# Finer-grained start of the projection stage: first activation group loaded and normalised tile by tile, first weight chunks split earlier

A Trainium2 kernel in raw Bass, reviewed for correctness before it was run.

## The reference

~~~python
import jax
import jax.numpy as jnp
from jax import lax
import numpy as np
D_MODEL = 1024
BATCH = 1
SEQ = 1024
DEPTH = 1
DEC_BATCH = 1
DEC_SEQ = 64
PAST_LEN = 128
CHUNK = 64
EPS = 1e-6
A_HEADS = 8
A_HEAD_DIM = 64
A_WIDTH = A_HEADS * A_HEAD_DIM
BAND_CHUNKS = 8
BAND_PAST = BAND_CHUNKS * CHUNK
BAND_LEN = BAND_PAST + CHUNK
REL_CLIP = 128
MASK_VALUE = -1e30
R_HEADS = 4
R_KEY_DIM = 128
R_VAL_DIM = 128
R_QK_WIDTH = R_HEADS * R_KEY_DIM
R_V_WIDTH = R_HEADS * R_VAL_DIM
ROPE_BASE = 10000.0
P_HEADS = 8
P_KEYS = 128
P_EXPERTS = P_KEYS * P_KEYS
P_QUERY_DIM = 256
P_HALF = P_QUERY_DIM // 2
P_TOPK = 16
P_TOKEN_BLOCK = 128
IN_SIZES = (A_WIDTH, A_WIDTH, A_WIDTH, R_QK_WIDTH, R_QK_WIDTH, R_V_WIDTH, R_V_WIDTH, D_MODEL, D_MODEL)
IN_WIDTH = sum(IN_SIZES)
kernel_name = "streaming_band_attn_retention_peer"
def rms_norm(x, g):
    xf = x.astype(jnp.float32)
    y = xf * lax.rsqrt(jnp.mean(xf * xf, axis=-1, keepdims=True) + EPS)
    return (y * g.astype(jnp.float32)).astype(x.dtype)
def rotary(x, pos):
    half = x.shape[-1] // 2
    inv = ROPE_BASE ** (-jnp.arange(half, dtype=jnp.float32) / half)
    ang = pos.astype(jnp.float32)[:, None] * inv[None, :]
    cos = jnp.cos(ang)[None, :, None, :]
    sin = jnp.sin(ang)[None, :, None, :]
    xf = x.astype(jnp.float32)
    x1, x2 = xf[..., :half], xf[..., half:]
    return jnp.concatenate([x1 * cos - x2 * sin, x1 * sin + x2 * cos], axis=-1).astype(x.dtype)
def mixer_inputs(h, pos, w_in, q_norm_g, k_norm_g):
    B, T, _ = h.shape
    z = h @ w_in
    offs = [int(o) for o in np.cumsum(IN_SIZES)[:-1]]
    qa, ka, va, qr, kr, vr, gr, gate_a, gate_r = jnp.split(z, offs, axis=-1)
    qa = rms_norm(qa.reshape(B, T, A_HEADS, A_HEAD_DIM), q_norm_g)
    ka = rms_norm(ka.reshape(B, T, A_HEADS, A_HEAD_DIM), k_norm_g)
    va = va.reshape(B, T, A_HEADS, A_HEAD_DIM)
    qr = rotary(qr.reshape(B, T, R_HEADS, R_KEY_DIM), pos)
    kr = rotary(kr.reshape(B, T, R_HEADS, R_KEY_DIM), pos) * (R_KEY_DIM ** -0.5)
    vr = vr.reshape(B, T, R_HEADS, R_VAL_DIM)
    return qa, ka, va, qr, kr, vr, gr, gate_a, gate_r
def band_attention(q, k, v, qpos, kpos, kvalid, rel_bias):
    s = jnp.einsum('bqhd,bkhd->bhqk', q, k).astype(jnp.float32) * (A_HEAD_DIM ** -0.5)
    rel = jnp.clip(qpos[:, None] - kpos[None, :], -REL_CLIP, REL_CLIP) + REL_CLIP
    s = s + rel_bias.astype(jnp.float32)[:, rel]
    s = jnp.where(kvalid[None, None, None, :], s, MASK_VALUE)
    p = jax.nn.softmax(s, axis=-1).astype(v.dtype)
    return jnp.einsum('bhqk,bkhd->bqhd', p, v)
def attention_prompt(q, k, v, rel_bias):
    B, S, H, Dh = q.shape
    nc = S // CHUNK
    kp = jnp.pad(k, ((0, 0), (BAND_PAST, 0), (0, 0), (0, 0)))
    vp = jnp.pad(v, ((0, 0), (BAND_PAST, 0), (0, 0), (0, 0)))
    qc = q.reshape(B, nc, CHUNK, H, Dh).swapaxes(0, 1)
    local_q = jnp.arange(CHUNK)
    local_k = jnp.arange(BAND_LEN) - BAND_PAST
    def one_chunk(args):
        c, qb = args
        start = c * CHUNK
        kb = lax.dynamic_slice_in_dim(kp, start, BAND_LEN, axis=1)
        vb = lax.dynamic_slice_in_dim(vp, start, BAND_LEN, axis=1)
        kvalid = (start + local_k) >= 0
        return band_attention(qb, kb, vb, local_q, local_k, kvalid, rel_bias)
    out = lax.map(one_chunk, (jnp.arange(nc), qc))
    return out.swapaxes(0, 1).reshape(B, S, H, Dh)
def retention_block(q, k, v, state):
    L = q.shape[1]
    dt = q.dtype
    log_gamma = jnp.log1p(-(2.0 ** (-5.0 - jnp.arange(R_HEADS, dtype=jnp.float32))))
    idx = jnp.arange(L, dtype=jnp.float32)
    diff = idx[:, None] - idx[None, :]
    decay = jnp.where(diff >= 0, jnp.exp(log_gamma[:, None, None] * jnp.maximum(diff, 0.0)), 0.0)
    inner = jnp.einsum('blhd,bmhd->bhlm', q, k) * decay.astype(dt)[None]
    o = jnp.einsum('bhlm,bmhe->blhe', inner, v)
    q_decay = jnp.exp(log_gamma[None, :] * (idx[:, None] + 1.0)).astype(dt)
    o = o + jnp.einsum('blhd,bhde->blhe', q, state) * q_decay[None, :, :, None]
    k_decay = jnp.exp(log_gamma[None, :] * (L - 1.0 - idx)[:, None]).astype(dt)
    state_decay = jnp.exp(log_gamma * L).astype(dt)
    new_state = state * state_decay[None, :, None, None] + jnp.einsum('blhd,lh,blhe->bhde', k, k_decay, v)
    return o, new_state
def retention_prompt(q, k, v):
    B, S, H, dk = q.shape
    nc = S // CHUNK
    def to_chunks(a):
        return a.reshape(B, nc, CHUNK, H, a.shape[-1]).swapaxes(0, 1)
    s0 = jnp.zeros((B, H, dk, v.shape[-1]), q.dtype)
    def step(s, qkv):
        o, s_new = retention_block(qkv[0], qkv[1], qkv[2], s)
        return s_new, o
    s_fin, o = lax.scan(step, s0, (to_chunks(q), to_chunks(k), to_chunks(v)))
    return o.swapaxes(0, 1).reshape(B, S, H, v.shape[-1]), s_fin
def peer(h, w_query, sub_keys, expert_u, expert_v):
    n = h.shape[0]
    nb = -(-n // P_TOKEN_BLOCK)
    hp = jnp.pad(h, ((0, nb * P_TOKEN_BLOCK - n), (0, 0))).reshape(nb, P_TOKEN_BLOCK, D_MODEL)
    def one_block(hb):
        t = hb.shape[0]
        qry = (hb @ w_query).reshape(t, P_HEADS, 2, P_HALF)
        s = jnp.einsum('thcd,hckd->thck', qry, sub_keys).astype(jnp.float32)
        top_s, top_i = lax.top_k(s, P_TOPK)
        cand_s = (top_s[:, :, 0, :, None] + top_s[:, :, 1, None, :]).reshape(t, P_HEADS, P_TOPK * P_TOPK)
        cand_i = (top_i[:, :, 0, :, None] * P_KEYS + top_i[:, :, 1, None, :]).reshape(t, P_HEADS, P_TOPK * P_TOPK)
        best_s, best_pos = lax.top_k(cand_s, P_TOPK)
        expert = jnp.take_along_axis(cand_i, best_pos, axis=-1)
        gate = jax.nn.softmax(best_s, axis=-1)
        a = jnp.einsum('td,thkd->thk', hb, expert_u[expert]).astype(jnp.float32)
        act = (jax.nn.gelu(a, approximate=False) * gate).astype(hb.dtype)
        return jnp.einsum('thk,thkd->td', act, expert_v[expert])
    out = lax.map(one_block, hp)
    return out.reshape(nb * P_TOKEN_BLOCK, D_MODEL)[:n]
def layer_forward(x, pos, attend, retain, p):
    (mix_g, w_in, q_g, k_g, rel_b, r_g, w_ba, w_br, w_o, ffn_g, w_q, s_keys, e_u, e_v) = p
    B, T, _ = x.shape
    h = rms_norm(x, mix_g)
    qa, ka, va, qr, kr, vr, gr, gate_a, gate_r = mixer_inputs(h, pos, w_in, q_g, k_g)
    oa, k_new, v_new = attend(qa, ka, va, rel_b)
    orr, s_new = retain(qr, kr, vr)
    branch_a = oa.reshape(B, T, A_WIDTH) @ w_ba
    branch_r = (rms_norm(orr, r_g).reshape(B, T, R_V_WIDTH) * jax.nn.silu(gr)) @ w_br
    merged = jax.nn.sigmoid(gate_a) * branch_a + jax.nn.sigmoid(gate_r) * branch_r
    x = x + merged @ w_o
    h2 = rms_norm(x, ffn_g).reshape(B * T, D_MODEL)
    x = x + peer(h2, w_q, s_keys, e_u, e_v).reshape(B, T, D_MODEL)
    return x, k_new, v_new, s_new
def setup_inputs(seed: int = 0) -> dict:
    key = jax.random.key(seed)
    ks = jax.random.split(key, 20)
    f32 = jnp.float32
    def nrm(k, shape, scale):
        return jax.random.normal(k, shape, f32) * scale
    rows = min(BAND_PAST, PAST_LEN)
    return {
        "x_prompt": nrm(ks[0], (BATCH, SEQ, D_MODEL), 1.0),
        "x_sample": nrm(ks[1], (DEC_BATCH, DEC_SEQ, D_MODEL), 1.0),
        "cache_attn_k": nrm(ks[2], (DEPTH, DEC_BATCH, rows, A_HEADS, A_HEAD_DIM), 1.0),
        "cache_attn_v": nrm(ks[3], (DEPTH, DEC_BATCH, rows, A_HEADS, A_HEAD_DIM), 1.0),
        "state_retention": nrm(ks[4], (DEPTH, DEC_BATCH, R_HEADS, R_KEY_DIM, R_VAL_DIM), 0.5),
        "mix_norm_g": 1.0 + nrm(ks[5], (DEPTH, D_MODEL), 0.02),
        "w_in": nrm(ks[6], (DEPTH, D_MODEL, IN_WIDTH), D_MODEL ** -0.5),
        "attn_q_norm_g": 1.0 + nrm(ks[7], (DEPTH, A_HEAD_DIM), 0.02),
        "attn_k_norm_g": 1.0 + nrm(ks[8], (DEPTH, A_HEAD_DIM), 0.02),
        "attn_rel_bias": nrm(ks[9], (DEPTH, A_HEADS, 2 * REL_CLIP + 1), 0.1),
        "ret_out_norm_g": 1.0 + nrm(ks[10], (DEPTH, R_HEADS, R_VAL_DIM), 0.02),
        "w_branch_attn": nrm(ks[11], (DEPTH, A_WIDTH, D_MODEL), A_WIDTH ** -0.5),
        "w_branch_ret": nrm(ks[12], (DEPTH, R_V_WIDTH, D_MODEL), R_V_WIDTH ** -0.5),
        "w_out": nrm(ks[13], (DEPTH, D_MODEL, D_MODEL), D_MODEL ** -0.5),
        "ffn_norm_g": 1.0 + nrm(ks[14], (DEPTH, D_MODEL), 0.02),
        "peer_w_query": nrm(ks[15], (DEPTH, D_MODEL, P_HEADS * P_QUERY_DIM), D_MODEL ** -0.5),
        "peer_sub_keys": nrm(ks[16], (DEPTH, P_HEADS, 2, P_KEYS, P_HALF), P_HALF ** -0.5),
        "peer_expert_u": nrm(ks[17], (DEPTH, P_EXPERTS, D_MODEL), D_MODEL ** -0.5),
        "peer_expert_v": nrm(ks[18], (DEPTH, P_EXPERTS, D_MODEL), P_HEADS ** -0.5),
    }
def reference(x_prompt, x_sample, cache_attn_k, cache_attn_v, state_retention,
              mix_norm_g, w_in, attn_q_norm_g, attn_k_norm_g, attn_rel_bias, ret_out_norm_g,
              w_branch_attn, w_branch_ret, w_out, ffn_norm_g, peer_w_query, peer_sub_keys,
              peer_expert_u, peer_expert_v):
    S = x_prompt.shape[1]
    T = x_sample.shape[1]
    pos_p = jnp.arange(S)
    pos_s = PAST_LEN + jnp.arange(T)
    keep_p = min(BAND_PAST, S)
    y_p, y_s = x_prompt, x_sample
    kp_l, vp_l, sp_l, ks_l, vs_l, ss_l = [], [], [], [], [], []
    for l in range(DEPTH):
        p = (mix_norm_g[l], w_in[l], attn_q_norm_g[l], attn_k_norm_g[l], attn_rel_bias[l],
             ret_out_norm_g[l], w_branch_attn[l], w_branch_ret[l], w_out[l], ffn_norm_g[l],
             peer_w_query[l], peer_sub_keys[l], peer_expert_u[l], peer_expert_v[l])
        def attend_prompt(q, k, v, rel_b):
            o = attention_prompt(q, k, v, rel_b)
            return o, k[:, S - keep_p:], v[:, S - keep_p:]
        def retain_prompt(q, k, v):
            return retention_prompt(q, k, v)
        ck, cv, cs = cache_attn_k[l], cache_attn_v[l], state_retention[l]
        def attend_sample(q, k, v, rel_b, ck=ck, cv=cv):
            r = ck.shape[1]
            kk = jnp.concatenate([ck, k], axis=1)
            vv = jnp.concatenate([cv, v], axis=1)
            qpos = jnp.arange(T)
            kpos = jnp.concatenate([jnp.arange(r) - r, jnp.arange(T)])
            kvalid = jnp.ones((r + T,), dtype=bool)
            return band_attention(q, kk, vv, qpos, kpos, kvalid, rel_b), k, v
        def retain_sample(q, k, v, cs=cs):
            return retention_block(q, k, v, cs)
        y_p, kp, vp, sp = layer_forward(y_p, pos_p, attend_prompt, retain_prompt, p)
        y_s, kn, vn, sn = layer_forward(y_s, pos_s, attend_sample, retain_sample, p)
        kp_l.append(kp); vp_l.append(vp); sp_l.append(sp)
        ks_l.append(kn); vs_l.append(vn); ss_l.append(sn)
    return (y_p, y_s, jnp.stack(kp_l), jnp.stack(vp_l), jnp.stack(sp_l),
            jnp.stack(ks_l), jnp.stack(vs_l), jnp.stack(ss_l))
_drawn_inputs = setup_inputs
def setup_inputs(seed=0):
    import zlib
    import numpy as np
    out = dict(_drawn_inputs(seed))
    spreads = {}
    factors = {'attn_q_norm_g': 8.0,
     'attn_k_norm_g': 2.981,
     'attn_rel_bias': 3.928,
     'ret_out_norm_g': 3.522,
     'cache_attn_k': 8.0,
     'cache_attn_v': 8.0,
     'ffn_norm_g': 3.274}
    for name, (base, spread) in spreads.items():
        noise = np.random.default_rng([zlib.crc32(name.encode()), seed]).standard_normal(out[name].shape)
        drawn = base * np.exp(spread * noise) if base else spread * noise
        out[name] = jnp.asarray(drawn.astype(out[name].dtype))
    for name, factor in factors.items():
        out[name] = (out[name] * factor).astype(out[name].dtype)
    return out
~~~

## The kernel before

This version passed the check below.

Parts that the change does not touch are left out, as marked.

~~~python
import math
from contextlib import ExitStack
import numpy as np
import concourse.bass as bass
from concourse import mybir
F32 = mybir.dt.float32
BF16 = mybir.dt.bfloat16
F32R = mybir.dt.float32r
U32 = mybir.dt.uint32
ALU = mybir.AluOpType
ACT = mybir.ActivationFunctionType
AX = mybir.AxisListType
P = 128
D = 1024
KD = D // P
SEQ, DEC, PAST = 1024, 64, 128
NP = SEQ // P
NT = NP + 1
TOK = SEQ + DEC
TPAD = NT * P
EPS = 1e-6
AH, AD = 8, 64
AW = AH * AD
BAND = 512
BT = BAND // P
CLIP = 128
MASK = -1e30
RH, RD = 4, 128
RW = RH * RD
ZW = 3 * AW + 4 * RW + 2 * D
O_A, O_R, O_G = 0, 3 * AW, 3 * AW + 4 * RW
KSCALE = float(RD) ** -0.5
PH, PK, TOPK = 8, 128, 16
HC = 2 * PH
SLOTS = PH * TOPK
LOWEST = -3.0e38
CHUNK = 64
NS = 3
N0 = NS * P
HS = 64
S0 = N0 + HS
TD = TOK - S0
NTD = TD // P
def at(start, size):
    return slice(start, start + size) if isinstance(start, int) else bass.ds(start, size)
def after(eng, sem, value):
    if not isinstance(value, int) or value > 0:
        eng.wait_ge(sem, value)
def across(row, parts=P):
    return bass.AP(row.tensor, row.offset, [[0, parts]] + [list(x) for x in row.ap])
class Stage:
    def __init__(self, nc, name):
        self.nc, self.name, self.ctx, self.sems = nc, name, ExitStack(), []
    def __enter__(self):
        self.ctx.__enter__()
        return self
    def __exit__(self, *e):
        self.ctx.__exit__(*e)
        self.nc.clear_and_free_semaphores(self.sems)
        self.nc.all_engine_barrier()
    def sb(self, name, shape, dt=F32):
        return self.ctx.enter_context(self.nc.sbuf_tensor(f"{self.name}_{name}", shape, dt))
    def pb(self, name, shape):
        return self.ctx.enter_context(self.nc.psum_tensor(f"{self.name}_{name}", shape, F32))
    def sem(self, name):
        self.sems.append(self.nc.alloc_semaphore(name=f"{self.name}_{name}"))
        return self.sems[-1]
    def block(self):
        return self.ctx.enter_context(self.nc.Block())
def project(nc, d):
    NB = ZW // 512
    GR = 3
    GN = NT // GR
    with Stage(nc, "prj") as s:
        x = s.sb("x", [P, 2, GN, D])
        gain = s.sb("gain", [P, D])
        ident = s.sb("ident", [P, P])
        half = s.sb("half", [P, GN])
        ms = s.sb("ms", [P, NT])
        rs = s.sb("rs", [P, NT])
        h = s.sb("h", [P, GN, D])
        hT = [s.sb("hT_hi", [P, KD, TPAD], F32R), s.sb("hT_lo", [P, KD, TPAD - P], F32R)]
        lo_rows = s.sb("lo_rows", [DEC, 512])
        w_hi = s.sb("w_hi", [P, 2, KD, 512], F32R)
        w_lo = s.sb("w_lo", [P, 2, KD, 512], F32R)
        w_raw = s.sb("w_raw", [P, 2, 2, 512])
        zo = s.sb("zo", [P, NT, 512])
        sq = zo[:, NT - 2:NT, :].rearrange("p a b -> p (a b)")
        tp = s.pb("tp", [P, 3, 512])
        zp = s.pb("zp", [P, 5, 512])
        gain_in, ident_in = s.sem("gain_in"), s.sem("ident_in")
        x_in = [s.sem(f"x_in{g}") for g in range(GR)]
        w_in = [s.sem("w_in0"), s.sem("w_in1")]
        half_set, squared, mean_ready, rs_ready = s.sem("half_set"), s.sem("squared"), s.sem("mean_ready"), s.sem("rs_ready")
        h_ready, turned, hT_hi_ready, hT_lo_ready = s.sem("h_ready"), s.sem("turned"), s.sem("hT_hi_ready"), s.sem("hT_lo_ready")
        w_hi_ready, w_lo_ready = s.sem("w_hi_ready"), s.sem("w_lo_ready")
        z_ready, z_out = s.sem("z_ready"), s.sem("z_out")
        pad_zeroed, lo_moved, z_summed = s.sem("pad_zeroed"), s.sem("lo_moved"), s.sem("z_summed")
        z_stored = [s.sem(f"z_stored{n}") for n in range(GR)]
        CH = KD // 2
        bank = lambda i: 4 if i == 8 else i % 4
        block = s.block()
        @block.sync
        def _(sp):
            w_v = d["w_in"].rearrange("(k p) n -> p k n", p=P)
            def load(b):
                for c in range(CH):
                    after(sp, w_lo_ready, CH * b + c - 1)
                    sp.dma_start(w_raw[:, c % 2, :, :], w_v[:, 2 * c:2 * c + 2, at(b * 512, 512)]).then_inc(w_in[c % 2], 16)
            def load_x(g):
                after(sp, h_ready, GN * (g - 1))
                sp.dma_start(x[:, g % 2, :, :], d["x"].rearrange("(n p) c -> p n c", p=P)[:, GN * g:GN * g + GN, :]
                             ).then_inc(x_in[g], 16)
            load_x(0)
            sp.dma_start(ident[:, :], d["ident"]).then_inc(ident_in, 16)
            sp.dma_start(gain[:, :], across(d["mix_g"])).then_inc(gain_in, 16)
            load(0)
            load_x(1)
            load_x(2)
            with sp.Fori(1, NB) as b:
                load(b)
        @block.gpsimd
        def _(pool):
            nc.gpsimd.memset(half[:, :], -0.5).then_inc(half_set, 1)
            pool.wait_ge(half_set, 1)
            for g in range(GR):
                pool.wait_ge(mean_ready, g + 1)
                nc.gpsimd.tensor_tensor(rs[:, GN * g:GN * g + GN], ms[:, GN * g:GN * g + GN], half[:, :], ALU.pow).then_inc(rs_ready, 1)
        @block.scalar
        def _(act):
            z_v = d["z"].rearrange("(n p) c -> p n c", p=P)
            def squares(g):
                act.wait_ge(x_in[g], 16)
                for i in range(GN * g, GN * g + GN):
                    after(act, squared, i)
                    nc.scalar.activation(sq, x[:, g % 2, i - GN * g, :], ACT.Square, accum_out=ms[:, i:i + 1]).then_inc(squared, 1)
            def high_h(g):
                for u in range(2 * GN):
                    i, c = GN * g + u // 2, u % 2
                    n = DEC if i == NT - 1 else P
                    act.wait_ge(turned, 2 * i + c + 1)
                    nc.scalar.copy(hT[0][:, 4 * c:4 * c + 4, i * P:i * P + n],
                                   tp[:, u % 3, :].rearrange("p (k t) -> p k t", k=4)[:, :, 0:n]).then_inc(hT_hi_ready, 1)
            def high_w(b, slot, chunks=range(CH)):
                for c in chunks:
                    act.wait_ge(w_in[c % 2], 32 * b + 16 * (c // 2) + 16)
                    after(act, z_ready, NT * (b - 1))
                    nc.scalar.copy(w_hi[:, slot, 2 * c:2 * c + 2, :], w_raw[:, c % 2, :, :]).then_inc(w_hi_ready, 1)
            def out(b, tiles):
                for i in tiles:
                    act.wait_ge(z_ready, NT * b + i + 1)
                    after(act, z_stored[i // GN], 16 * b)
                    if i < NT - 1:
                        nc.scalar.copy(zo[:, i, :], zp[:, bank(i), :]).then_inc(z_out, 1)
                    else:
                        after(act, z_summed, b)
                        nc.scalar.copy(lo_rows[:, :], zp[DEC:P, bank(i), :]).then_inc(lo_moved, 1)
                    if i % GN == GN - 1:
                        act.wait_ge(z_out, (NT - 1) * (b + 1) if i == NT - 1 else (NT - 1) * b + i + 1)
                        if i == NT - 1:
                            act.wait_ge(pad_zeroed, 1)
                            act.wait_ge(z_summed, b + 1)
                        act.dma_start(z_v[:, i - GN + 1:i + 1, at(b * 512, 512)],
                                      zo[:, i - GN + 1:i + 1, :]).then_inc(z_stored[i // GN], 16)
            def step(b, slot, last=False):
                out(b, range(0, 3))
                if not last:
                    high_w(b + 1, 1 - slot, (0, 1))
                out(b, range(3, 5))
                if not last:
                    high_w(b + 1, 1 - slot, (2, 3))
                out(b, range(5, NT))
            squares(0)
            high_h(0)
            high_w(0, 0)
            squares(1)
            out(0, (0, 1))
            high_h(1)
            squares(2)
            out(0, (2, 3, 4))
            high_h(2)
            high_w(1, 1)
            out(0, (5, 6, 7, 8))
            with act.Fori(0, NB // 2 - 1) as pair:
                step(2 * pair + 1, 1)
                step(2 * pair + 2, 0)
            step(NB - 2, 1)
            step(NB - 1, 0, last=True)
            for g in range(GR):
                act.wait_ge(z_stored[g], 16 * NB)
        @block.vector
        def _(dve):
            V = nc.vector
            def norm(g):
                dve.wait_ge(squared, GN * g + GN)
                V.tensor_scalar(ms[:, GN * g:GN * g + GN], ms[:, GN * g:GN * g + GN], 1.0 / D, EPS, ALU.mult, ALU.add
                                ).then_inc(mean_ready, 1)
                dve.wait_ge(rs_ready, g + 1)
                for u in range(GN):
                    i = GN * g + u
                    after(dve, turned, 2 * (i - GN) + 2)
                    V.scalar_tensor_tensor(out=h[:, u, :], in0=x[:, g % 2, u, :], scalar=rs[:, i:i + 1], in1=gain[:, :],
                                           op0=ALU.mult, op1=ALU.mult).then_inc(h_ready, 1)
            def low_h(g):
                for u in range(2 * GN):
                    i, c = GN * g + u // 2, u % 2
                    dve.wait_ge(hT_hi_ready, 2 * i + c + 1)
                    n = DEC if i == NT - 1 else P
                    low = hT[0][:, 4 * c:4 * c + 4, i * P + DEC:(i + 1) * P] if i == NT - 1 else hT[1][:, 4 * c:4 * c + 4, i * P:(i + 1) * P]
                    V.tensor_tensor(low, tp[:, u % 3, :].rearrange("p (k t) -> p k t", k=4)[:, :, 0:n],
                                    hT[0][:, 4 * c:4 * c + 4, i * P:i * P + n].bitcast(F32), ALU.subtract).then_inc(hT_lo_ready, 1)
            def low_w(b, slot):
                for c in range(CH):
                    dve.wait_ge(w_hi_ready, CH * b + c + 1)
                    V.tensor_tensor(w_lo[:, slot, 2 * c:2 * c + 2, :], w_raw[:, c % 2, :, :],
                                    w_hi[:, slot, 2 * c:2 * c + 2, :].bitcast(F32), ALU.subtract).then_inc(w_lo_ready, 1)
            def sum_rows(b):
                dve.wait_ge(lo_moved, b + 1)
                after(dve, z_stored[GR - 1], 16 * b)
                V.tensor_tensor(zo[0:DEC, NT - 1, :], zp[0:DEC, bank(NT - 1), :], lo_rows[:, :], ALU.add).then_inc(z_summed, 1)
            dve.wait_ge(gain_in, 16)
            norm(0)
            low_h(0)
            low_w(0, 0)
            norm(1)
            low_h(1)
            norm(2)
            V.memset(zo[DEC:P, NT - 1, :], 0.0).then_inc(pad_zeroed, 1)
            low_h(2)
            low_w(1, 1)
            sum_rows(0)
            with dve.Fori(1, NB // 2) as pair:
                low_w(2 * pair, 0)
                sum_rows(2 * pair - 1)
                low_w(2 * pair + 1, 1)
                sum_rows(2 * pair)
            low_w(NB - 1, 0)
            sum_rows(NB - 2)
            sum_rows(NB - 1)
        @block.tensor
        def _(pe):
            pe.wait_ge(ident_in, 16)
            passes = ((0, 0), (0, 1), (1, 0))
            def turn(g):
                for u in range(2 * GN):
                    i, c = GN * g + u // 2, u % 2
                    pe.wait_ge(h_ready, i + 1)
                    after(pe, hT_lo_ready, 2 * i + c - 2)
                    for k in range(4):
                        last = nc.tensor.transpose(tp[:, u % 3, k * P:(k + 1) * P],
                                                   h[:, u // 2, (4 * c + k) * P:(4 * c + k + 1) * P], ident[:, :])
                    last.then_inc(turned, 1)
            def multiply(b, slot, tiles=range(NT)):
                for i in tiles:
                    if isinstance(b, int) and b == 0:
                        pe.wait_ge(hT_lo_ready, 2 * i + 2)
                    if i < NT - 1:
                        after(pe, z_out, (NT - 1) * b + i - 3)
                    else:
                        after(pe, z_summed, b)
                    for k in range(KD):
                        if i == 0 and k % 2 == 0:
                            pe.wait_ge(w_lo_ready, CH * b + k // 2 + 1)
                        todo = ((0, 0), (0, 1)) if i == NT - 1 else passes
                        for n, (p, q) in enumerate(todo):
                            last = nc.tensor.matmul(zp[:, bank(i), :], hT[p][:, k, i * P:(i + 1) * P],
                                                    (w_hi, w_lo)[q][:, slot, k, :],
                                                    start=(k == 0 and n == 0), stop=(k == KD - 1 and n == len(todo) - 1))
                    last.then_inc(z_ready, 1)
            turn(0)
            multiply(0, 0, (0, 1))
            turn(1)
            multiply(0, 0, (2, 3, 4))
            turn(2)
            multiply(0, 0, (5, 6, 7, 8))
            with pe.Fori(0, NB // 2) as pair:
                multiply(2 * pair + 1, 1)
                multiply(2 * pair + 2, 0)
def gammas():
    return [1.0 - 2.0 ** (-5.0 - h) for h in range(RH)]
def mix(nc, d):
    with Stage(nc, "mix") as s:
        w_a = s.sb("w_a", [P, AW // P, D])
        w_r = s.sb("w_r", [P, RW // P, D])
        w_o = s.sb("w_o", [P, KD, D])
        ident = s.sb("ident", [P, P])
        bias8 = s.sb("bias8", [P, AH, (BT + 1) * P])
        keysT = s.sb("keysT", [P, AH // 2, NP * P])
        vals = s.sb("vals", [P, NP, AW])
        qpad = s.sb("qpad", [P, AH, P])
        za = s.sb("za", [P, 3 * AW])
        zqk = s.sb("zqk", [P, 2 * RW])
        zvg = s.sb("zvg", [P, 2 * RW])
        zg = s.sb("zg", [P, 2 * D])
        x = s.sb("x", [P, D])
        cs = s.sb("cs", [P, 2, RD // 2])
        sq = s.sb("sq", [P, D])
        qk = s.sb("qk", [P, 2 * AW])
        g_qk = s.sb("g_qk", [P, 2, AD])
        g_r = s.sb("g_r", [P, RW])
        g_f = s.sb("g_f", [P, D])
        part = s.sb("part", [P, KD, P])
        rot = s.sb("rot", [P, 2 * RH, RD])
        rqT = s.sb("rqT", [P, RH, P])
        rqdT = s.sb("rqdT", [P, RH, P])
        rkT = s.sb("rkT", [P, RH, P])
        inner = s.sb("inner", [P, RH, P])
        decay = s.sb("decay", [P, RH, P])
        q_dec = s.sb("q_dec", [P, RH, P])
        k_dec = s.sb("k_dec", [P, 2, RH])
        state = s.sb("state", [P, 2, RH, RD])
        ro = s.sb("ro", [P, RW])
# ... lines 313 to 316 left out
        tT = s.sb("tT", [P, KD, P])
        half = s.sb("half", [P, 16])
        qk_ms, qk_rs = s.sb("qk_ms", [P, 16]), s.sb("qk_rs", [P, 16])
        r_ms, r_rs = s.sb("r_ms", [P, RH]), s.sb("r_rs", [P, RH])
        f_ms, f_rs = s.sb("f_ms", [P, 1]), s.sb("f_rs", [P, 1])
        neg_max, den, rden = s.sb("neg_max", [P, AH]), s.sb("den", [P, AH]), s.sb("rden", [P, AH])
        S = s.pb("S", [P, 2, 1024])
        X = s.pb("X", [P, 3, 512])
        M = s.pb("M", [P, 512])
        heads4 = lambda ap: ap.rearrange("p (h e) -> p h e", h=RH)
        four = lambda ap: ap.rearrange("p (k t) -> p k t", k=4)
        BW = (BT + 1) * P
        mark = s.sb("mark", [P, AH])
        flip = s.sb("flip", [P, P])
        bias_rev = w_o[:, :, :].rearrange("p k n -> p (k n)")[:, 0:AH * BW].rearrange("p (h n) -> p h n", h=AH)
        names = """ident_in w_a_in w_r_in w_o_in bias_in bias_turned const_in cache_in za_in zqk_in zvg_in zg_in x_in state_in
            bias_set zeros_set halves_set
            qk_squared qk_summed qk_mean qk_rs_ready qk_scaled qk_ready v_ready
# ... lines 335 to 342 left out
            k_stored v_stored x2_stored h2_stored h2_kept state_stored""".split()
        (ident_in, w_a_in, w_r_in, w_o_in, bias_in, bias_turned, const_in, cache_in, za_in, zqk_in, zvg_in, zg_in, x_in, state_in,
         bias_set, zeros_set, halves_set,
         qk_squared, qk_summed, qk_mean, qk_rs_ready, qk_scaled, qk_ready, v_ready,
# ... lines 347 to 369 left out
        KEPT = NP - 1 - 2
# ... lines 371 to 375 left out
        def _(sp):
# ... lines 377 to 402 left out
            def step(i, past):
# ... lines 404 to 408 left out
                if has(m):
                    after(sp, x2_stored, 16 * m)
                    after(sp, h2_ready, m)
                    if has(i - 2) and keeps(i - 2):
                        sp.dma_start(d["h2"][at((i - 2) * P, P), :], sq[:, :]).then_inc(h2_kept, 16)
                    sp.dma_start(x[:, :], d["x"][at(m * P, P), :]).then_inc(x_in, 16)
                if has(i + 1):
                    load_z(i + 1)
# ... lines 417 to 458 left out
            sp.wait_ge(v_stored, 16 * (NP - BT + 1))
        @block.gpsimd
        def _(pool):
            nc.gpsimd.memset(half[:, :], -0.5).then_inc(halves_set, 1)
            pool.wait_ge(halves_set, 1)
            def prepare(m):
# ... lines 465 to 467 left out
                if keeps(m - 3):
                    after(pool, h2_kept, 16 * (m - 2))
                nc.gpsimd.tensor_tensor(sq[:, :], za[:, 0:2 * AW], za[:, 0:2 * AW], ALU.mult).then_inc(qk_squared, 1)
                nc.gpsimd.tensor_copy(vals[:, slot, :], za[:, 2 * AW:3 * AW]).then_inc(v_ready, 1)
                pool.wait_ge(qk_mean, m + 1)
                nc.gpsimd.tensor_tensor(qk_rs[:, :], qk_ms[:, :], half[:, :], ALU.pow).then_inc(qk_rs_ready, 1)
            def rotary(m):
                pool.wait_ge(zqk_in, 32 * m + 32)
# ... lines 476 to 481 left out
                sin = cs[:, 1:2, :].broadcast_to([P, 2 * RH, RD // 2])
                for n, (a, ta, b, tb, op, out) in enumerate(((x1, cos, x2_, sin, ALU.subtract, rot[:, :, 0:RD // 2]),
                                                             (x1, sin, x2_, cos, ALU.add, rot[:, :, RD // 2:RD]))):
                    nc.gpsimd.tensor_tensor(pa, a, ta, ALU.mult).then_inc(rot_part, 1)
                    nc.gpsimd.tensor_tensor(pb_, b, tb, ALU.mult).then_inc(rot_part, 1)
                    pool.wait_ge(rot_part, 5 * m + 3 * n + 2)
                    nc.gpsimd.tensor_tensor(out, pa, pb_, op).then_inc(rot_part if n == 0 else rotated, 1)
                    if n == 0:
                        pool.wait_ge(rot_part, 5 * m + 3)
            def step(i, past):
                if has(i):
                    pool.wait_ge(rotated, i + 1)
                    pool.wait_ge(rk_turned, i + 1)
                    kdec = k_dec[:, 1 if sample(i) else 0, :].rearrange("p (h o) -> p h o", o=1).broadcast_to([P, RH, RD])
                    nc.gpsimd.tensor_tensor(rot[:, RH:, :], rot[:, RH:, :], kdec, ALU.mult).then_inc(k_decayed, 1)
                if has(i + 1):
                    prepare(i + 1)
                if has(i):
# ... lines 500 to 502 left out
                    else:
                        pool.wait_ge(h2_turned, 2 * (i - 1))
                    nc.gpsimd.tensor_tensor(sq[:, 0:RW], ro[:, :], ro[:, :], ALU.mult).then_inc(r_squared, 1)
                if has(i + 1):
                    rotary(i + 1)
                if has(i):
                    pool.wait_ge(r_mean, i + 1)
                    nc.gpsimd.tensor_tensor(r_rs[:, :], r_ms[:, :], half[:, 0:RH], ALU.pow).then_inc(r_rs_ready, 1)
                if has(i - 1):
                    pool.wait_ge(f_mean, i)
                    nc.gpsimd.tensor_tensor(f_rs[:, :], f_ms[:, :], half[:, 0:1], ALU.pow).then_inc(f_rs_ready, 1)
            nc.gpsimd.memset(qpad[:, :, :], 0.0).then_inc(zeros_set, 1)
            nc.gpsimd.memset(state[:, 0, :, :], 0.0).then_inc(zeros_set, 1)
            prepare(0)
            rotary(0)
# ... lines 518 to 520 left out
        def _(act):
# ... lines 522 to 537 left out
            def step(i, past):
                def exp(h):
                    if has(i) and h < AH:
                        W = width(i, past)
# ... lines 542 to 609 left out
        def _(dve):
            V = nc.vector
            def norms_mean(m):
                dve.wait_ge(qk_squared, m + 1)
                V.tensor_reduce(qk_ms[:, :], sq[:, :].rearrange("p (h e) -> p h e", e=AD), AX.X, ALU.add).then_inc(qk_summed, 1)
                dve.wait_ge(qk_summed, m + 1)
                V.tensor_scalar(qk_ms[:, :], qk_ms[:, :], 1.0 / AD, EPS, ALU.mult, ALU.add).then_inc(qk_mean, 1)
            def norms_scale(m):
                dve.wait_ge(qk_rs_ready, m + 1)
# ... lines 619 to 630 left out
            def step(i, past):
                st = 1 if sample(i) else 0
                b0 = (BT - past) * P
                def softmax(h):
                    if has(i):
                        W = width(i, past)
# ... lines 637 to 676 left out
                if has(i):
                    dve.wait_ge(r_squared, i + 1)
                    V.tensor_reduce(r_ms[:, :], heads4(sq[:, 0:RW]), AX.X, ALU.add).then_inc(r_summed, 1)
                    dve.wait_ge(r_summed, i + 1)
                    V.tensor_scalar(r_ms[:, :], r_ms[:, :], 1.0 / RD, EPS, ALU.mult, ALU.add).then_inc(r_mean, 1)
                softmax(6)
                gate(3)
# ... lines 684 to 706 left out
                if has(i - 1):
                    dve.wait_ge(x_in, 16 * i)
                    for n in range(2):
                        dve.wait_ge(proj_ready, 2 * (i - 1) + n + 1)
# ... lines 711 to 717 left out
                    dve.wait_ge(f_squared, i)
                    V.tensor_scalar(f_ms[:, :], f_ms[:, :], 1.0 / D, EPS, ALU.mult, ALU.add).then_inc(f_mean, 1)
            norms_mean(0)
            for h in range(AH):
# ... lines 722 to 734 left out
        def _(pe):
# ... lines 736 to 759 left out
            def step(i, past):
                st = 1 if sample(i) else 0
                first = 0 if isinstance(i, int) and i < BT or sample(i) else (i - BT) * P
                n_keys = past + 1
                def scores(h):
                    if has(i) and h < AH:
                        W = width(i, past)
                        after(pe, p_out, AH * i + h - 1)
                        last = mm(S[:, h % 2, 0:min(W, 512)], qpad[:, h, :], keysT[:, h // 2, at(first, min(W, 512))])
                        if W > 512:
                            last = mm(S[:, h % 2, 512:W], qpad[:, h, :], keysT[:, h // 2, at(first + 512, W - 512)])
                        last.then_inc(scores_ready, 1)
                def turn_probs(h):
# ... lines 773 to 923 left out
def route(nc, d):
    COVER = ((0, 0, 1, 16), (16, 1, 3, 8), (40, 4, 4, 4), (56, 8, 8, 1))
    assert all(any(a0 <= a < a0 + n and (a + 1) * (w + 1) > TOPK for _, a0, n, w in COVER) for a in range(TOPK))
    CANDS = 64
    SLOT = 2
    with Stage(nc, "rt") as s:
# ... lines 930 to 967 left out
        def _(sp):
            h2_v = d["h2T"].rearrange("(k p) t -> p k t", p=P)
            w_v = d["w_q"].rearrange("(k p) n -> p k n", p=P)
            for t in range(NT):
                after(sp, q_ready, HC * (t - 1))
                sp.dma_start(h2T[:, t % 2, :, :], h2_v[:, :, t * P:(t + 1) * P]).then_inc(h2_in[t % 2], 16)
                if t == 0:
                    for c in range(4):
                        sp.dma_start(wq[:, :, c * 512:(c + 1) * 512], w_v[:, :, c * 512:(c + 1) * 512]).then_inc(w_in[c], 16)
                        if c == 0:
                            sp.dma_start(keys[:, :, :], d["keys"]).then_inc(const_in, 16)
                            sp.dma_start(ident[:, :], d["ident"]).then_inc(const_in, 16)
        @block.gpsimd
        def _(pool):
            nc.gpsimd.iota(iota16[:, :], [[1, TOPK]], base=0, channel_multiplier=0,
                           allow_small_or_imprecise_dtypes=True).then_inc(iota_set, 1)
            def decode(t):
                for c in range(2):
                    pool.wait_ge(hit_ready, 2 * t + c + 1)
                    pool.wait_ge(keyed, 2 * t + c + 1)
                    h4 = hit[:, c, :, :].rearrange("p a (k h) -> p a k h", h=PH)
                    nc.gpsimd.tensor_tensor(h4, h4, tf[:, c, :, :].rearrange("p a (o h) -> p a o h", o=1)
                                            .broadcast_to([P, TOPK, TOPK, PH]), ALU.mult).then_inc(picked, 1)
                pool.wait_ge(picked, 2 * t + 2)
                for n, rows in enumerate((8, 4, 2)):
                    nc.gpsimd.tensor_tensor(hit[:, :, 0:rows, :], hit[:, :, 0:rows, :], hit[:, :, rows:2 * rows, :], ALU.add
                                            ).then_inc(folded, 1)
                    pool.wait_ge(folded, 3 * t + n + 1)
                if t <= NS + 1:
                    after(pool, eid_ready, t)
                if t > NS:
                    pool.wait_ge(out_turned, t - NS + 1)
                nc.gpsimd.tensor_tensor(out[:, 0:2, :], hit[:, :, 0, :], hit[:, :, 1, :], ALU.add).then_inc(decoded, 1)
            for t in range(NT - 1):
                decode(t)
# ... lines 1003 to 1048 left out
        def _(dve):
            V = nc.vector
# ... lines 1051 to 1055 left out
            def take_wait(c=0):
                V.memset(mark[:, c:c + 1], 0.0)
            def tile(t, u, first=False):
                for h in range(HC):
                    if h % 4 == 0:
# ... lines 1061 to 1079 left out
                if isinstance(t, int) and 1 <= t <= NS + 1:
                    numbers(t - 1)
                if not first:
                    gates(t - 1)
                for p0, a0, rows, w in COVER:
# ... lines 1085 to 1156 left out
            def decode(t):
# ... lines 1158 to 1162 left out
                dve.wait_ge(picked, 2 * t + 2)
                for n, rows in enumerate((8, 4, 2)):
                    V.tensor_tensor(hit[:, :, 0:rows, :], hit[:, :, 0:rows, :], hit[:, :, rows:2 * rows, :], ALU.add
                                    ).then_inc(folded, 1)
# ... lines 1167 to 1169 left out
            def gates(t):
# ... lines 1171 to 1179 left out
                V.tensor_tensor(out[:, 2, :].rearrange("p (k h) -> p h k", h=PH), shift[:, :, :],
                                den[:, 1, :].rearrange("p (h o) -> p h o", o=1).broadcast_to([P, PH, TOPK]), ALU.mult).then_inc(out_ready, 1)
            tile(0, 0, first=True)
            for t in range(1, NT):
                tile(t, t % 2)
# ... lines 1185 to 1228 left out
def spread(nc, d):
    B = 8
    BANKS = 4
    with Stage(nc, "spr") as s:
# ... lines 1233 to 1248 left out
        FREE = 2
# ... lines 1250 to 1255 left out
        def steps(t, n):
            return enumerate([t * (P // B) + q for q in range(n // B)])
        @block.sync
        def _(sp):
# ... lines 1260 to 1268 left out
            sp.wait_ge(g_stored[1], 16 * (NTD // 2) + 16)
        @block.gpsimd
        def _(pool):
            nc.gpsimd.iota(iota[:, :], [[1, P]], base=0, channel_multiplier=0,
                           allow_small_or_imprecise_dtypes=True).then_inc(iota_set, 1)
        @block.vector
# ... lines 1275 to 1332 left out
def experts(nc, d):
    NQ = PK // 2
    NG = 2
    GW = TD // NG
    ND = 2 * NTD
    RING = 8
    PARTS = ((NS, SLOTS // 2),) + tuple((t, SLOTS) for t in range(NS))
    NP_ = len(PARTS)
    PHASES = 2 * NP_
    START = [sum(PARTS[r % NP_][1] for r in range(p)) for p in range(PHASES + 1)]
    PICKS = START[NP_]
    FIRST = [-(-NQ * n // START[PHASES]) for n in START]
    BETWEEN = (1, 2, 1, 2, 1, 2, 2, 1, 2, 1)
    LATE = (0, 0, 2, 2, 2, 2, 2, 2, 2, 1)
    UPS = 2 * NG * KD
# ... lines 1348 to 1357 left out
    with Stage(nc, "exp") as s:
# ... lines 1359 to 1397 left out
        def _(sp):
# ... lines 1399 to 1425 left out
            sp.wait_ge(y_stored, 16 * NTD + 16)
        @block.gpsimd
        def _(pool):
            def split_u(j):
                pool.wait_ge(u_hi_ready, j + 1)
                nc.gpsimd.tensor_tensor(u[1][:, j % 2, :], u_raw[:, j % 2, :], u[0][:, j % 2, :].bitcast(F32),
                                        ALU.subtract).then_inc(u_lo_ready, 1)
            def split_v(j):
                pool.wait_ge(v_hi_ready, j + 1)
                nc.gpsimd.tensor_tensor(v[1][:, j % 4, :], v_raw[:, j % 2, :], v[0][:, j % 4, :].bitcast(F32),
                                        ALU.subtract).then_inc(v_lo_ready, 1)
            def fetch(n):
# ... lines 1438 to 1440 left out
                c = column(n)
                nc.gpsimd.indirect_dma_start(
                    out=ring[:, n % RING, :], out_offset=None, in_=d["u_rows"] if n < PICKS else d["v"],
                    in_offset=bass.IndirectOffsetOnAxis(ap=eid[:, c:c + 1], axis=0)).then_inc(row_in[n % RING], 16)
# ... lines 1445 to 1448 left out
            for q in range(NQ):
# ... lines 1450 to 1463 left out
                if q == FIRST[NP_ - 1] + 1:
                    pool.wait_ge(now_set, NP_ - 1)
                    pool.wait_ge(u_lo_ready, 2 * q + 3)
                    nc.gpsimd.memset(own[HS:P, 0, :], 0.0).then_inc(half_zeroed, 1)
                    pool.wait_ge(half_zeroed, 1)
        @block.scalar
        def _(act):
# ... lines 1471 to 1484 left out
            def gelu(j, g):
                act.wait_ge(up_ready, NG * j + g + 1)
                nc.scalar.activation(up[:, g, 0:GW], up[:, g, 0:GW], ACT.Gelu).then_inc(gelu_ready, 1)
            def high_am(j, g, half, o, q):
                act.wait_ge(prod_ready, NG * j + g + 1)
                after(act, down_ready, ND * (q - 1))
                nc.scalar.copy(am[0][:, half, o, cols(g)], up[:, g, 0:GW]).then_inc(am_hi_ready, 1)
            def turn_over(q):
                p = phase_of(q)
# ... lines 1494 to 1518 left out
            def store(p):
                t = PARTS[p % NP_][0]
                act.wait_ge(now_out, p - NP_ + 1)
                act.dma_start(d["yp"][t * P:t * P + P, :], own[:, p % 2, :]).then_inc(own_stored, 16)
            def step(q, half, first=False, next_u=True):
                if not first:
                    gelu(2 * q - 1, 1)
                    turn_over(q)
                high_u(2 * q + 1, 1, q)
                if not first:
                    high_am(2 * q - 1, 1, 1 - half, 1, q - 1)
                high_v(2 * q, 2 * half, q)
                gelu(2 * q, 0)
                high_am(2 * q, 0, half, 0, q)
                high_v(2 * q + 1, 2 * half + 1, q)
                gelu(2 * q, 1)
                if next_u:
                    high_u(2 * q + 2, 0, q + 1)
                high_am(2 * q, 1, half, 0, q)
                gelu(2 * q + 1, 0)
                high_am(2 * q + 1, 0, half, 1, q)
            high_u(0, 0, 0)
            act.wait_ge(own_in[0], 32)
            nc.scalar.copy(now[:, :], own[:, 0, :]).then_inc(now_set, 1)
            for q in range(NQ):
                step(q, q % 2, first=q == 0, next_u=q < NQ - 1)
            gelu(PK - 1, 1)
            high_am(PK - 1, 1, 1, 1, NQ - 1)
# ... lines 1547 to 1551 left out
        def _(dve):
            V = nc.vector
# ... lines 1554 to 1561 left out
            def low_am(j, g):
                dve.wait_ge(am_hi_ready, NG * j + g + 1)
                half, o = j // 2 % 2, j % 2
                V.tensor_tensor(am[1][:, half, o, cols(g)], up[:, g, 0:GW], am[0][:, half, o, cols(g)].bitcast(F32), ALU.subtract
                                ).then_inc(am_lo_ready, 1)
            def add(q, m):
# ... lines 1568 to 1636 left out
        def _(pe):
            passes = ((0, 0), (0, 1), (1, 0))
            def up_part(q, w):
# ... lines 1640 to 1645 left out
                if isinstance(q, int) and q == 0 and w < KD:
                    pe.wait_ge(h2_lo_ready, k + 1)
                for n, (a, b) in enumerate(passes):
                    last = nc.tensor.matmul(up[:, g, 0:GW], u[a][:, o, k * P:(k + 1) * P], h2[b][:, k, cols(g)],
                                            start=(k == 0 and n == 0), stop=(k == KD - 1 and n == 2))
                if k == KD - 1:
                    last.then_inc(up_ready, 1)
            def down_part(q, half, m):
                t, c = m // 2, slice(m % 2 * 512, m % 2 * 512 + 512)
                bank = (2 * (1 - half) + m) % 4
                if m == 0:
                    pe.wait_ge(v_lo_ready, 2 * q)
# ... lines 1658 to 1661 left out
                for o in range(2):
                    for n, (a, b) in enumerate(passes):
                        last = nc.tensor.matmul(vp[:, bank, :], am[b][:, 1 - half, o, t * P:t * P + P],
                                                v[a][:, 2 * (1 - half) + o, c], start=(o == 0 and n == 0), stop=(o == 1 and n == 2))
                last.then_inc(down_ready, 1)
            def step(q, half, up_=True, down=True):
                for m in range(ND):
                    if up_:
                        for w in range(UPS * m // ND, UPS * (m + 1) // ND):
                            up_part(q, w)
                    if down:
                        down_part(q, half, m)
            step(0, 0, down=False)
            step(1, 1)
# ... lines 1676 to 1679 left out
def consts():
    f = np.float32
    half = RD // 2
    pos = np.concatenate([np.arange(SEQ), PAST + np.arange(DEC), np.zeros(TPAD - TOK)]).astype(f)
    inv = f(10000.0) ** (-np.arange(half, dtype=f) / f(half))
    ang = pos[:, None] * inv[None, :]
    g = np.array([1.0 - 2.0 ** (-5.0 - h) for h in range(RH)])
# ... lines 1687 to 1709 left out
def program(nc, d):
    for name, shape in (("z", (TPAD, ZW)), ("x2", (TPAD, D)), ("h2T", (D, TPAD)), ("route", (P, 3, NTD * P)),
                        ("gates", (PK, PK, TD)), ("h2", (TPAD, D)), ("gate", (NS + 1, P, SLOTS))):
        d[name] = nc.dram_tensor(f"scratch_{name}", shape, F32, kind="Internal").ap()
    d["eid"] = nc.dram_tensor("scratch_eid", (NS + 1, P, SLOTS), U32, kind="Internal").ap()
# ... lines 1715 to 1719 left out
OUTPUTS = {"yp": ((SEQ, D), (1, SEQ, D)), "ys": ((DEC, D), (1, DEC, D)),
# ... lines 1721 to 1724 left out
def kernel(**inputs):
# ... lines 1726 to 1729 left out
    for name, a in {**consts(), **layout({k: np.asarray(v) for k, v in inputs.items()})}.items():
        arrays[f"in_{name}"] = np.ascontiguousarray(a)
        d[name] = nc.dram_tensor(f"in_{name}", a.shape, mybir.dt.from_np(a.dtype), kind="ExternalInput").ap()
    for name, (shape, _) in OUTPUTS.items():
        d[name] = nc.dram_tensor(f"out_{name}", shape, F32, kind="ExternalOutput").ap()
    program(nc, d)
    r = run_bass_kernel_spmd(nc, [arrays], core_ids=[0])
    return tuple(r.results[0][f"out_{name}"].reshape(shape) for name, (_, shape) in OUTPUTS.items())
~~~

## The change

The change shortens the start-up of the projection stage. The first three row tiles of x arrive in three separate DMAs, and each tile's squares, mean, power and scaling proceed as soon as that tile is there, through a `NORMS` list of three single tiles followed by two groups of three. The first two weight chunks of block 0 are split into high and low parts before the transposed activations are handled, so the weight loads behind them start sooner.

~~~diff
--- before.py
+++ after.py
@@ -97,8 +97,9 @@
         z_ready, z_out = s.sem("z_ready"), s.sem("z_out")
         pad_zeroed, lo_moved, z_summed = s.sem("pad_zeroed"), s.sem("lo_moved"), s.sem("z_summed")
         z_stored = [s.sem(f"z_stored{n}") for n in range(GR)]
         CH = KD // 2
+        NORMS = tuple((i, i + 1) for i in range(GN)) + tuple((GN * g, GN * g + GN) for g in range(1, GR))
         bank = lambda i: 4 if i == 8 else i % 4
         block = s.block()
         @block.sync
         def _(sp):
@@ -110,9 +111,10 @@
             def load_x(g):
                 after(sp, h_ready, GN * (g - 1))
                 sp.dma_start(x[:, g % 2, :, :], d["x"].rearrange("(n p) c -> p n c", p=P)[:, GN * g:GN * g + GN, :]
                              ).then_inc(x_in[g], 16)
-            load_x(0)
+            for i in range(GN):
+                sp.dma_start(x[:, 0, i, :], d["x"][i * P:i * P + P, :]).then_inc(x_in[0], 16)
             sp.dma_start(ident[:, :], d["ident"]).then_inc(ident_in, 16)
             sp.dma_start(gain[:, :], across(d["mix_g"])).then_inc(gain_in, 16)
             load(0)
             load_x(1)
@@ -122,17 +124,20 @@
         @block.gpsimd
         def _(pool):
             nc.gpsimd.memset(half[:, :], -0.5).then_inc(half_set, 1)
             pool.wait_ge(half_set, 1)
-            for g in range(GR):
-                pool.wait_ge(mean_ready, g + 1)
-                nc.gpsimd.tensor_tensor(rs[:, GN * g:GN * g + GN], ms[:, GN * g:GN * g + GN], half[:, :], ALU.pow).then_inc(rs_ready, 1)
+            for n, (i, j) in enumerate(NORMS):
+                pool.wait_ge(mean_ready, n + 1)
+                nc.gpsimd.tensor_tensor(rs[:, i:j], ms[:, i:j], half[:, 0:j - i], ALU.pow).then_inc(rs_ready, 1)
         @block.scalar
         def _(act):
             z_v = d["z"].rearrange("(n p) c -> p n c", p=P)
             def squares(g):
-                act.wait_ge(x_in[g], 16)
+                if g:
+                    act.wait_ge(x_in[g], 16)
                 for i in range(GN * g, GN * g + GN):
+                    if g == 0:
+                        act.wait_ge(x_in[0], 16 * i + 16)
                     after(act, squared, i)
                     nc.scalar.activation(sq, x[:, g % 2, i - GN * g, :], ACT.Square, accum_out=ms[:, i:i + 1]).then_inc(squared, 1)
             def high_h(g):
                 for u in range(2 * GN):
@@ -170,10 +175,11 @@
                 if not last:
                     high_w(b + 1, 1 - slot, (2, 3))
                 out(b, range(5, NT))
             squares(0)
+            high_w(0, 0, (0, 1))
             high_h(0)
-            high_w(0, 0)
+            high_w(0, 0, (2, 3))
             squares(1)
             out(0, (0, 1))
             high_h(1)
             squares(2)
@@ -190,15 +196,16 @@
                 act.wait_ge(z_stored[g], 16 * NB)
         @block.vector
         def _(dve):
             V = nc.vector
-            def norm(g):
-                dve.wait_ge(squared, GN * g + GN)
-                V.tensor_scalar(ms[:, GN * g:GN * g + GN], ms[:, GN * g:GN * g + GN], 1.0 / D, EPS, ALU.mult, ALU.add
-                                ).then_inc(mean_ready, 1)
-                dve.wait_ge(rs_ready, g + 1)
-                for u in range(GN):
-                    i = GN * g + u
+            def norm(n):
+                first, end = NORMS[n]
+                g = first // GN
+                dve.wait_ge(squared, end)
+                V.tensor_scalar(ms[:, first:end], ms[:, first:end], 1.0 / D, EPS, ALU.mult, ALU.add).then_inc(mean_ready, 1)
+                dve.wait_ge(rs_ready, n + 1)
+                for i in range(first, end):
+                    u = i - GN * g
                     after(dve, turned, 2 * (i - GN) + 2)
                     V.scalar_tensor_tensor(out=h[:, u, :], in0=x[:, g % 2, u, :], scalar=rs[:, i:i + 1], in1=gain[:, :],
                                            op0=ALU.mult, op1=ALU.mult).then_inc(h_ready, 1)
             def low_h(g):
@@ -208,24 +215,26 @@
                     n = DEC if i == NT - 1 else P
                     low = hT[0][:, 4 * c:4 * c + 4, i * P + DEC:(i + 1) * P] if i == NT - 1 else hT[1][:, 4 * c:4 * c + 4, i * P:(i + 1) * P]
                     V.tensor_tensor(low, tp[:, u % 3, :].rearrange("p (k t) -> p k t", k=4)[:, :, 0:n],
                                     hT[0][:, 4 * c:4 * c + 4, i * P:i * P + n].bitcast(F32), ALU.subtract).then_inc(hT_lo_ready, 1)
-            def low_w(b, slot):
-                for c in range(CH):
+            def low_w(b, slot, chunks=range(CH)):
+                for c in chunks:
                     dve.wait_ge(w_hi_ready, CH * b + c + 1)
                     V.tensor_tensor(w_lo[:, slot, 2 * c:2 * c + 2, :], w_raw[:, c % 2, :, :],
                                     w_hi[:, slot, 2 * c:2 * c + 2, :].bitcast(F32), ALU.subtract).then_inc(w_lo_ready, 1)
             def sum_rows(b):
                 dve.wait_ge(lo_moved, b + 1)
                 after(dve, z_stored[GR - 1], 16 * b)
                 V.tensor_tensor(zo[0:DEC, NT - 1, :], zp[0:DEC, bank(NT - 1), :], lo_rows[:, :], ALU.add).then_inc(z_summed, 1)
             dve.wait_ge(gain_in, 16)
-            norm(0)
+            for n in range(GN):
+                norm(n)
+            low_w(0, 0, (0, 1))
             low_h(0)
-            low_w(0, 0)
-            norm(1)
+            low_w(0, 0, (2, 3))
+            norm(GN)
             low_h(1)
-            norm(2)
+            norm(GN + 1)
             V.memset(zo[DEC:P, NT - 1, :], 0.0).then_inc(pad_zeroed, 1)
             low_h(2)
             low_w(1, 1)
             sum_rows(0)
~~~

## The check

The check is the build for the chip, then a run in the instruction-level simulator with its race detector on. The run must end, and the outputs must be finite and agree with the reference within bounds. The ways it can end:

A. it passes
B. a data race: two accesses to the same memory (SBUF, PSUM or DRAM) that nothing orders, a PSUM bank conflict among them
C. a semaphore race: a wait that different increments can meet, or an increment or clear that is not ordered with a wait and can change what the wait sees
D. deadlock or hang: instructions wait on each other for ever, whether the build finds the cycle, the simulator stops, or the run times out
E. NaN or inf turns up in an output or on the way
F. wrong values: finite, but they differ from the reference by more than the check allows
G. a read of memory that was never written or still holds another tile's data, or an access out of bounds
H. the build refuses the kernel: no space, an operand or instruction that the hardware rules do not allow, or a check of the builder such as low-precision accumulation
I. the chip stops the program with an error

## The review, before the run

**Counts on the norm chain.** `NORMS` is (0,1), (1,2), (2,3), (3,6), (6,9).
- DVE increments `mean_ready` once per entry, Pool waits `n + 1`, and Pool answers with one `rs_ready`. That is five of each.
- DVE calls `norm(0..2)`, `norm(3)` and `norm(4)`, in Pool's order.
- `squared >= end` takes 1, 2, 3, 6, 9 against nine ACT increments.
- `half[:, 0:j - i]` has width 1 or 3, which is inside `[P, GN]`.
- `g = first // GN` gives 0, 0, 0, 1, 2, and `u = i - GN * g` stays within 0..2.
- ACT may write `ms[:, 1:2]` while DVE works on `ms[:, 0:1]`. The columns are disjoint. The same holds for `rs`.

**Buffers h and x.** For i < 3 the `turned` threshold is at most 0, so there is no wait and the slots are fresh. `load_x(2)` reuses x slot 0 after `h_ready >= 3`, which implies `squared >= 3`, so both readers are done.

**Weight reordering.**
- ACT now copies chunks 0 and 1 before `high_h(0)`. DVE runs `low_w(0, 0, (0, 1))` before `low_h(0)`.
- `w_hi_ready` and `w_lo_ready` still count 1..4 in chunk order.
- SP loads chunk 2 after `w_lo_ready >= 1` and chunk 3 after 2. Each `w_in` semaphore therefore has one DMA in flight.
- ACT does not need DVE for chunks 0 and 1. DVE's `low_h(0)` needs `high_h(0)`, which needs PE's `turn(0)`, which needs h already made. There is no cycle.
- `load_x(1)` sits behind `load(0)`, which now unblocks earlier. `squares(1)` comes after ACT's chunks 2 and 3, so nothing waits on itself.

**Scratch and PSUM.** `sq` aliases the last two `zo` tiles. The pad memset still follows `squared >= 9`, and `out` for tiles 7 and 8 still follows `squares(2)`. `tp` and `zp` banks keep their old ordering.

**Shapes and numerics.** `d["x"][i * P:i * P + P, :]` is `[128, 1024]`, matching `x[:, 0, i, :]`. It holds the same rows as the old rearranged view. The arithmetic per tile is unchanged.

**Least trusted place: `x_in[0]`.** Three DMAs are issued back to back with no wait between them:
`sp.dma_start(x[:, 0, i, :], d["x"][i * P:i * P + P, :]).then_inc(x_in[0], 16)`.
ACT takes them one at a time:
`act.wait_ge(x_in[0], 16 * i + 16)`.

The thresholds are 16, 32 and 48. Only 48 requires all three DMAs. A value of 16 names a quantity of increments, not tile 0.

The Trainium skill's DMA page says that a DMA is spread over up to 16 engines that each post +1, and that completion is not FIFO per issuing engine. With 128 partitions all 16 engines take part. If engines 0–7 have finished tiles 0 and 1 while engines 8–15 have finished nothing, the count is already 16. ACT would then square partitions of tile 0 that have not landed. The page describes this very case and prescribes one semaphore per in-flight slot.

No other line closes the gap. The three DMAs share the SP queue, but that does not order their completion. ACT's squares feed `ms` and through it `rs`, so `h[:, 0, :]` and `h[:, 1, :]` inherit the weakness.

The visible rest of the kernel avoids the pattern. The old code had one DMA per `x_in[g]`. `w_in` alternates two semaphores with a consumer wait in between. `route` gives its four weight chunks four separate `w_in[c]`. Where several DMAs share one semaphore, as with `zqk_in`, the visible wait is for the full total `32 * m + 32`. A race detector should object to the first partial wait on `x_in[0]`, even if simulated timing delivers the tiles in order and the values come out right.

The remaining doubt is whether the detector treats same-queue DMAs as ordered, or names the fault as a data race on x.

Chances: A 8%, B 8%, C 79%, D 2%, E 0.5%, F 1%, G 1%, H 0.5%, I 0%.

Forecast: C

## The result

The version failed with a semaphore race.

~~~text
SemaphoreRace: Activation (I-122) waits for semaphore $102 prj_x_in0 >= 16, which can be met by SP (I-52) (incremented it to 16) and also by SP (I-54) (incremented it to 48): on hardware the wait may pass after either.
~~~

## The repair

A later version passed the same check. Against the failing version:

~~~diff
--- before.py
+++ after.py
@@ -84,18 +84,19 @@
         w_hi = s.sb("w_hi", [P, 2, KD, 512], F32R)
         w_lo = s.sb("w_lo", [P, 2, KD, 512], F32R)
         w_raw = s.sb("w_raw", [P, 2, 2, 512])
         zo = s.sb("zo", [P, NT, 512])
         sq = zo[:, NT - 2:NT, :].rearrange("p a b -> p (a b)")
         tp = s.pb("tp", [P, 3, 512])
         zp = s.pb("zp", [P, 5, 512])
         gain_in, ident_in = s.sem("gain_in"), s.sem("ident_in")
         x_in = [s.sem(f"x_in{g}") for g in range(GR)]
+        tile_in = [s.sem(f"tile_in{i}") for i in range(GN)]
         w_in = [s.sem("w_in0"), s.sem("w_in1")]
         half_set, squared, mean_ready, rs_ready = s.sem("half_set"), s.sem("squared"), s.sem("mean_ready"), s.sem("rs_ready")
         h_ready, turned, hT_hi_ready, hT_lo_ready = s.sem("h_ready"), s.sem("turned"), s.sem("hT_hi_ready"), s.sem("hT_lo_ready")
         w_hi_ready, w_lo_ready = s.sem("w_hi_ready"), s.sem("w_lo_ready")
         z_ready, z_out = s.sem("z_ready"), s.sem("z_out")
         pad_zeroed, lo_moved, z_summed = s.sem("pad_zeroed"), s.sem("lo_moved"), s.sem("z_summed")
         z_stored = [s.sem(f"z_stored{n}") for n in range(GR)]
         CH = KD // 2
         NORMS = tuple((i, i + 1) for i in range(GN)) + tuple((GN * g, GN * g + GN) for g in range(1, GR))
@@ -107,19 +108,19 @@
             def load(b):
                 for c in range(CH):
                     after(sp, w_lo_ready, CH * b + c - 1)
                     sp.dma_start(w_raw[:, c % 2, :, :], w_v[:, 2 * c:2 * c + 2, at(b * 512, 512)]).then_inc(w_in[c % 2], 16)
             def load_x(g):
                 after(sp, h_ready, GN * (g - 1))
                 sp.dma_start(x[:, g % 2, :, :], d["x"].rearrange("(n p) c -> p n c", p=P)[:, GN * g:GN * g + GN, :]
                              ).then_inc(x_in[g], 16)
             for i in range(GN):
-                sp.dma_start(x[:, 0, i, :], d["x"][i * P:i * P + P, :]).then_inc(x_in[0], 16)
+                sp.dma_start(x[:, 0, i, :], d["x"][i * P:i * P + P, :]).then_inc(tile_in[i], 16)
             sp.dma_start(ident[:, :], d["ident"]).then_inc(ident_in, 16)
             sp.dma_start(gain[:, :], across(d["mix_g"])).then_inc(gain_in, 16)
             load(0)
             load_x(1)
             load_x(2)
             with sp.Fori(1, NB) as b:
                 load(b)
         @block.gpsimd
         def _(pool):
@@ -130,19 +131,19 @@
                 nc.gpsimd.tensor_tensor(rs[:, i:j], ms[:, i:j], half[:, 0:j - i], ALU.pow).then_inc(rs_ready, 1)
         @block.scalar
         def _(act):
             z_v = d["z"].rearrange("(n p) c -> p n c", p=P)
             def squares(g):
                 if g:
                     act.wait_ge(x_in[g], 16)
                 for i in range(GN * g, GN * g + GN):
                     if g == 0:
-                        act.wait_ge(x_in[0], 16 * i + 16)
+                        act.wait_ge(tile_in[i], 16)
                     after(act, squared, i)
                     nc.scalar.activation(sq, x[:, g % 2, i - GN * g, :], ACT.Square, accum_out=ms[:, i:i + 1]).then_inc(squared, 1)
             def high_h(g):
                 for u in range(2 * GN):
                     i, c = GN * g + u // 2, u % 2
                     n = DEC if i == NT - 1 else P
                     act.wait_ge(turned, 2 * i + c + 1)
                     nc.scalar.copy(hT[0][:, 4 * c:4 * c + 4, i * P:i * P + n],
                                    tp[:, u % 3, :].rearrange("p (k t) -> p k t", k=4)[:, :, 0:n]).then_inc(hT_hi_ready, 1)
~~~

## Which parts matter

Each of these was run through the same check:

- only the part of the repair at lines 93 to 93 (from `w_in = [s.sem("w_in0"), s.sem("w_in1")]`) of the failing version: failed with a semaphore race, as before
- the repair without its part at lines 116 to 116 (from `sp.dma_start(x[:, 0, i, :], d["x"][i * P:i * P + P, :]).then_inc(x_in[`) of the failing version: deadlocked ("DeadlockException: Deadlock detected! / simulate(): machine quiescent with 48 timeline(s) still parked — deadlock: /   core 0 I-110: parked on SemWait { wait: SyncWait { sync_type: semaphore, id: 112, ant_name: Some("prj_mean_ready"), wait_mode: sem_ge_imm, wait_value: Some(1), wait_reg: None }, receive_overhead_ns: 35 }")
- the repair without its part at lines 139 to 139 (from `act.wait_ge(x_in[0], 16 * i + 16)`) of the failing version: deadlocked ("DeadlockException: Deadlock detected! / simulate(): machine quiescent with 48 timeline(s) still parked — deadlock: /   core 0 I-110: parked on SemWait { wait: SyncWait { sync_type: semaphore, id: 112, ant_name: Some("prj_mean_ready"), wait_mode: sem_ge_imm, wait_value: Some(1), wait_reg: None }, receive_overhead_ns: 35 }")

## Why

**The fault.** The change replaces one DMA of the first three x tiles with three DMAs that share one semaphore:

`sp.dma_start(x[:, 0, i, :], d["x"][i * P:i * P + P, :]).then_inc(x_in[0], 16)`

Nothing waits between the three issues. ACT then takes the tiles one at a time:

`act.wait_ge(x_in[0], 16 * i + 16)`

The thresholds are 16, 32 and 48; the first two would be sound only if the DMAs completed one after another in issue order. A threshold of 16 counts increments and does not say which DMA made them. Three DMAs in flight post up to 48 increments, and any 16 of them satisfy the first wait. If half of tile 0's engines and half of tile 1's have posted, that is 8 + 8 = 16, while half of tile 0 is still on its way. Likewise 32 can be reached with increments from tile 2 standing in for missing ones from tile 1. Only 48 needs every increment.

**How the message arises.** A threshold of 16 on `x_in[0]` occurs only for `i == 0`, so I-122 is the wait before tile 0's squares. Only these three SP DMAs increment `x_in[0]`, because `load_x` is now called for 1 and 2 only. In the simulated order I-52 took the semaphore to 16 and I-54 took it to 48, so they were the first and the third to count. The detector found nothing that orders the third DMA's increments after the wait, so either could meet it.

**The repair.** It has three parts: the declaration `tile_in = [s.sem(f"tile_in{i}") for i in range(GN)]`, the increment `.then_inc(tile_in[i], 16)`, and the wait `act.wait_ge(tile_in[i], 16)`. Each semaphore now receives 16 from exactly one DMA, so 16 on `tile_in[i]` means that all of tile i has landed. This cures the fault rather than silencing the check, since the ambiguity between tiles is gone.

**The runs of parts.**
- The declaration alone leaves the shared semaphore in use, and the race remains.
- Without the changed DMA line, the DMAs still increment `x_in[0]` while ACT waits on `tile_in[i]`, which nobody increments.
- Without the changed wait, the DMAs increment `tile_in[i]` while ACT waits on `x_in[0]`, which nobody increments any more.

The last two deadlock with the same report. ACT stands at its wait before the first Square, so `squared` stays 0. DVE stands at `dve.wait_ge(squared, end)` in `norm(0)`, ahead of its `mean_ready` increment. Pool stands at `pool.wait_ge(mean_ready, n + 1)` with n = 0, which is the parked wait for `prj_mean_ready` at 1. This is a missing increment, not a cycle.

So the increment and the wait must change together, and both need the declaration. The `NORMS` list, the reordered `high_w` and `low_w` calls and the narrower `half` slice stayed as they were and had no part in the fault.

**Not settled.** The message names I-54 and not the DMA that took the count to 32, and no run shows why. Whether the wait for 32 would have been reported by itself was not run. A single wait for 48 before the first square should also be sound, at the cost of the tile-by-tile start; not run.

## On a chip

The fault could do harm on a chip: ACT could square partitions of a tile that have not landed, which would give wrong values with no error. The Trainium skill's DMA page (DMA: Bandwidth & Descriptors) reports this on trn2, in one test program, as stale partitions when two DMAs in flight shared one semaphore, and says that separate semaphores removed it. This kernel itself was not shown on a chip.

## The review in hindsight

The review was right in both letter and place. The deciding step was to ask what the threshold proves: "A value of 16 names a quantity of increments, not tile 0." It then built a concrete split, with engines 0–7 done on two tiles and the others on none, and looked for any other line that could order the three DMAs. It expected the detector to object to the first partial wait on `x_in[0]`, and the message names the wait for 16.

Its remaining doubt was whether the detector takes DMAs on one queue as ordered, or names the fault as a data race on x. The result answers both for this case: it did not take these DMAs' increments as ordered, and it named a semaphore race.

One small flaw lies in the comparison with the rest of the kernel. The review offers `zqk_in` as a case where several DMAs share a semaphore and the wait is for the full total. Only the wait, `pool.wait_ge(zqk_in, 32 * m + 32)`, is printed; the DMAs that increment it are among the lines left out. That there are several was read off the number 32. The forecast did not rest on this point.

## What to carry to other kernels

When one DMA is split into several so that a consumer can start on the first piece, give each piece its own semaphore, or wait for the total of all the increments that may be in flight on the shared one. With several DMAs in flight on one semaphore, a threshold below the total does not tell which have landed, even when one engine issues them in order. For every partial threshold, list all the increments that may be in flight at that wait and check whether a later DMA's can fill the count. When the semaphore is replaced, move increment and wait together: here each one changed without the other ended in a deadlock.
